# A change to a kernel

A Trainium2 kernel in Tile. Each change is traced through the code before it is run; then its result is given, and at the end why.

## The inputs

From the reference program:

~~~python
D_MODEL = 1024
BATCH = 1
SEQ = 1024
DEPTH = 2
DEC_BATCH = 8
DEC_SEQ = 1
PAST_LEN = 512
PAGE_SIZE = 128
N_MIXERS = 2
N_A_LAYERS = (DEPTH + 1) // 2
N_B_LAYERS = DEPTH // 2
CHUNK = 128
D_SGU = D_MODEL
SGU_GROUPS = 8
SGU_GROUP_DIM = D_SGU // SGU_GROUPS
N_HEADS = 8
HEAD_DIM = D_MODEL // N_HEADS
N_KV_HEADS = 2
KV_GROUP = N_HEADS // N_KV_HEADS
N_IDX_HEADS = 8
IDX_DIM = 64
TOPK_MAX = 256
Q_BLOCK = 128
Q_COLS = N_HEADS * HEAD_DIM
KV_COLS = N_KV_HEADS * HEAD_DIM
QI_COLS = N_IDX_HEADS * IDX_DIM
PROJ_B = Q_COLS + 2 * KV_COLS + QI_COLS + IDX_DIM + N_IDX_HEADS
D_FF = 2816
CONV_W = 3
ALPHA = (2 * DEPTH) ** 0.25
BETA = (8 * DEPTH) ** -0.25
LN_EPS = 1e-5
N_MOD = 6
kernel_name = 'hybrid_sgu_dsa_convglu_step'
~~~

The reference program's inputs, by name, type and shape:

~~~text
x_prompt: float32 [1, 1024, 1024]
x_sample: float32 [8, 1, 1024]
cache_k: float32 [1, 40, 128, 2, 128]
cache_v: float32 [1, 40, 128, 2, 128]
cache_kidx: float32 [1, 40, 128, 64]
state_conv: float32 [2, 8, 2, 2816]
page_table: int32 [8, 4]
c_prompt: float32 [1, 1024]
c_sample: float32 [8, 1024]
w_ada: float32 [2, 1024, 6144]
b_ada: float32 [2, 6144]
ln_g: float32 [2, 2, 1024]
ln_b: float32 [2, 2, 1024]
sgu_w_in: float32 [1, 1024, 2048]
sgu_b_in: float32 [1, 2048]
sgu_norm_g: float32 [1, 1024]
sgu_norm_b: float32 [1, 1024]
sgu_w_s: float32 [1, 8, 128, 128]
sgu_b_s: float32 [1, 8, 128]
sgu_w_out: float32 [1, 1024, 1024]
dsa_w_in: float32 [1, 1024, 2120]
dsa_w_out: float32 [1, 1024, 1024]
ffn_w_up: float32 [2, 1024, 5632]
ffn_conv_w: float32 [2, 3, 2816]
ffn_conv_b: float32 [2, 2816]
ffn_w_down: float32 [2, 2816, 1024]
~~~

## The kernel

This version passes the check below. Parts that the changes do not touch are left out, as marked.

~~~python
from collections import deque
from contextlib import ExitStack
import concourse.bass as bass
import concourse.tile as tile
from concourse import mybir
from concourse._compat import with_exitstack
F32 = mybir.dt.float32
F32R = mybir.dt.float32r
I32 = mybir.dt.int32
BF = mybir.dt.bfloat16
AF = mybir.ActivationFunctionType
OP = mybir.AluOpType
AX = mybir.AxisListType
D = 1024
KT = 8
NPT = 1024
NB = 8
T = NPT + NB
F = 2816
FT = 22
ALPHA = 4.0 ** 0.25
EPS = 1e-5
CH = [(0, 384), (384, 384), (768, 264)]
NEG = -1.0e30
BIG = 3.0e38
SCALE = 128 ** -0.5
KEEP_P = 256
KEEP_S = 128
NS = 513
SLOT = 1032
@with_exitstack
def hybrid_step(
    ctx: ExitStack, tc: tile.TileContext,
    x_prompt, x_sample, cache_k, cache_v, cache_kidx, state_conv, page_table, c_prompt, c_sample,
    w_ada, b_ada, ln_g, ln_b, sgu_w_in, sgu_b_in, sgu_norm_g, sgu_norm_b, sgu_w_s, sgu_b_s, sgu_w_out,
    dsa_w_in, dsa_w_out, ffn_w_up, ffn_conv_w, ffn_conv_b, ffn_w_down,
    y_prompt, y_sample, o_kp, o_vp, o_kip, o_ks, o_vs, o_kis, o_sgu, o_convp, o_convs,
):
    nc = tc.nc
    V, A, G, PE, SP = nc.vector, nc.scalar, nc.gpsimd, nc.tensor, nc.sync
    big = ctx.enter_context(tc.tile_pool(name="big", bufs=1))
    rpool = ctx.enter_context(tc.tile_pool(name="rp", bufs=1))
    tp = ctx.enter_context(tc.tile_pool(name="tp", bufs=1))
    wp = ctx.enter_context(tc.tile_pool(name="wp", bufs=4))
    raws = ctx.enter_context(tc.tile_pool(name="raws", bufs=3))
    sm = ctx.enter_context(tc.tile_pool(name="sm", bufs=1))
    dram = ctx.enter_context(tc.tile_pool(name="dram", bufs=1, space=bass.MemoryType.DRAM))
    psum = ctx.enter_context(tc.tile_pool(name="psum", bufs=4, space=bass.MemoryType.PSUM))
    if MANUAL:
        ctx.enter_context(tc.manual_schedule())
    BUFS = {"T": 13, "P": 2, "E": 2}
    def Tt(name, dt=F32, tag="T", n=SLOT):
        return tp.tile([128, n], dt, name=name, tag=tag, bufs=BUFS[tag])
    def bank(tag="A"):
        return psum.tile([128, 512], F32, name="ps" + tag, tag="ps" + tag)
    def mm(out, l, r, start, stop):
        PE.matmul(out, l, r, start=start, stop=stop)
    def mm3(out, w, x, first, last):
        mm(out, w[0], x[0], first, False)
        mm(out, w[0], x[1], False, False)
        mm(out, w[1], x[0], False, last)
    def mm3m(out, w, x, first, last):
        mm(out, w[0], x[0], first, False)
        mm(out, w[1], x[0], False, False)
        mm(out, w[0], x[1], False, last)
    def f(ap):
        return ap.bitcast(F32)
    def split(hi, lo, src, e_hi, e_lo):
        if e_hi == "A":
            A.activation(hi, src, AF.Copy)
        elif e_hi == "G":
            G.tensor_scalar(hi, src, 1.0, 0.0, op0=OP.mult, op1=OP.add)
        else:
            V.tensor_copy(hi, src)
        (V if e_lo == "V" else G).tensor_tensor(lo, src, f(hi), op=OP.subtract)
    def load_w(src, cols, pool=None, eng="GG"):
        n = KT * cols
        raw = raws.tile([128, SLOT], F32, name="raw", tag="raw")
        SP.dma_start(raw[:, :n].rearrange("p (k c) -> p k c", k=KT), src.rearrange("(k p) c -> p k c", p=128))
        if pool:
            hi, lo = Tt("whi", F32R, pool), Tt("wlo", F32R, pool)
        else:
            hi = wp.tile([128, SLOT], F32R, name="whi", tag="W")
            lo = wp.tile([128, SLOT], F32R, name="wlo", tag="W")
        split(hi[:, :n], lo[:, :n], raw[:, :n], eng[0], eng[1])
        return (hi[:, :n].rearrange("p (k c) -> p k c", k=KT), lo[:, :n].rearrange("p (k c) -> p k c", k=KT))
    def load_rows(src, pool=None, eng="GG"):
        raw = raws.tile([128, SLOT], F32, name="raw", tag="raw")
        SP.dma_start(raw[:, :1024], src)
        if pool:
            hi, lo = Tt("whi", F32R, pool), Tt("wlo", F32R, pool)
        else:
            hi = wp.tile([128, SLOT], F32R, name="whi", tag="W")
            lo = wp.tile([128, SLOT], F32R, name="wlo", tag="W")
        split(hi[:, :1024], lo[:, :1024], raw[:, :1024], eng[0], eng[1])
        return hi, lo
    Hh = big.tile([128, KT, T], F32R, name="Hh")
    Hl = big.tile([128, KT, T], F32R, name="Hl")
    def load_half(src, j, eng):
        raw = raws.tile([128, SLOT], F32, name="raw", tag="raw")
        SP.dma_start(raw[:, :512].rearrange("p (k c) -> p k c", k=4),
                     src[512 * j:512 * j + 512, :].rearrange("(k p) c -> p k c", p=128))
        w = wp.tile([128, SLOT], F32R, name="wh", tag="W")
        split(w[:, 0:512], w[:, 512:1024], raw[:, :512], eng[0], eng[1])
        return [w[:, 512 * i:512 * i + 512].rearrange("p (k c) -> p k c", k=4) for i in range(2)]
    fq = deque()
    def pump(n=1):
        for _ in range(n):
            if fq:
                fq.popleft()()
    def drain():
        while fq:
            fq.popleft()()
    def dense(w, cols, c, tag="A"):
        c0, n = CH[c]
        b = bank(tag)
        for k in range(KT):
            mm3(b[:cols, :n], (w[0][:, k, :cols], w[1][:, k, :cols]), (Hh[:, k, c0:c0 + n], Hl[:, k, c0:c0 + n]),
                k == 0, k == KT - 1)
        return b
    def dense_half(w, j, c, b):
        c0, n = CH[c]
        for k in range(4):
            mm3(b[:, :n], (w[0][:, k, :], w[1][:, k, :]), (Hh[:, 4 * j + k, c0:c0 + n], Hl[:, 4 * j + k, c0:c0 + n]),
                j == 0 and k == 0, j == 1 and k == 3)
    def blocks_of(c):
        return [[0, 1, 2], [3, 4, 5], [6, 7, 8]][c]
    def ntok(j):
        return 128 if j < 8 else 8
    ident = sm.tile([128, 128], F32, name="ident")
    V.memset(ident, 1.0)
    G.affine_select(out=ident, in_=ident, pattern=[[-1, 128]], compare_op=OP.is_equal, fill=0.0, base=0,
                    channel_multiplier=1)
    mhalf = sm.tile([128, 1], F32, name="mhalf")
    V.memset(mhalf, -0.5)
    def tr(out, in_):
        PE.transpose(out, in_, ident[:in_.shape[0], :in_.shape[0]])
# ... lines 138 to 141 left out
    SCT = sm.tile([128, KT, 32], F32, name="SCT", tag="x1")
# ... lines 143 to 147 left out
    MOD = [sm.tile([128, 48, 9], F32, name=f"MOD{l}") for l in range(2)]
# ... lines 149 to 159 left out
    PAR = sm.tile([128, NPAR], F32, name="PAR")
    def load_params():
        PROW = Tt("prow", tag="E")
# ... lines 163 to 176 left out
    def ada_round(L, r, mk):
        st = {}
        def step(k):
            if k == 0:
                st["b"] = bank("B")
            rw = [mk(), mk()]
            for half in range(2):
                SP.dma_start(rw[half][:, :1024],
                             w_ada[L, k * 128:(k + 1) * 128, 2048 * r + 1024 * half:2048 * r + 1024 * half + 1024])
            for g in range(4):
                PE.matmul(st["b"][32 * g:32 * g + 32, :512], SCT[:, k, :], rw[g // 2][:, (g % 2) * 512:(g % 2 + 1) * 512],
                          start=(k == 0), stop=(k == KT - 1), skip_group_check=True)
        def fin():
            S = mk()
            A.activation(S[:, :512], st["b"], AF.Copy)
            b2 = bank("B")
            for j in range(4):
                tr(b2[:, j * 128:(j + 1) * 128], S[:, j * 128:(j + 1) * 128])
            bb = PAR[:, pBADA + L * 48 + 16 * r:pBADA + L * 48 + 16 * r + 16].rearrange("p (g j) -> p g j", j=4)
            mo = MOD[L][:, 16 * r:16 * r + 16, :].rearrange("p (g j) c -> p g j c", j=4)
            src = b2.rearrange("p (j g c) -> p g j c", j=4, g=4)
            for g in range(4):
                V.tensor_tensor(mo[:, g], src[:, g, :, 0:9], bb[:, g].unsqueeze(2).to_broadcast([128, 4, 9]), op=OP.add)
        out = [lambda k=k: step(k) for k in range(KT)]
        out.append(fin)
        return out
    def rawmk():
        return raws.tile([128, SLOT], F32, name="raw", tag="raw")
    XT = {}
    def newR(name, dt=F32):
        return [rpool.tile([128, KT, CH[c][1]], dt, name=f"{name}{c}", tag=f"R{c}") for c in range(3)]
    R = newR("R")
    def fetch_x(c):
        for j in blocks_of(c):
            XT[j] = rawmk() if c == 0 else Tt("xt")
            SP.dma_start(XT[j][:ntok(j), :D],
                         x_prompt[0, j * 128:(j + 1) * 128, :] if j < 8 else x_sample.rearrange("b s d -> (b s) d"))
    def turn_x(c):
        for k in range(KT):
            b = bank("A")
            for i, j in enumerate(blocks_of(c)):
                tr(b[:, i * 128:i * 128 + ntok(j)], XT[j][:ntok(j), k * 128:(k + 1) * 128])
            if k % 2:
                V.tensor_copy(R[c][:, k, :], b[:, :CH[c][1]])
            else:
                A.activation(R[c][:, k, :], b[:, :CH[c][1]], AF.Copy)
    win = sgu_w_in[0]
    zorder = list(range(8, 16)) + list(range(8))
    pieces = {}
    def zload(i):
        if i < 16:
            m = zorder[i]
            pieces[i] = load_w(win[:, m * 128:(m + 1) * 128], 128, eng="AV" if i < 2 else "GG")
        elif i < 24:
            dt = i - 16
            pieces[i] = load_w(sgu_w_out[0][:, dt * 128:(dt + 1) * 128], 128, pool=[None, None, "T", "T", "T", "T", "T", "T"][dt])
    def mod(L, i):
        return MOD[L][:, 8 * i:8 * i + 8, :]
    def gates(L, i, name):
        gp = sm.tile([128, KT], F32, name=name, tag="gp")
        gs = sm.tile([128, KT, NB], F32, name=name + "s", tag="gs")
        V.tensor_scalar(gp, mod(L, i)[:, :, 0], 1.0, None, op0=OP.add)
        V.tensor_scalar(gs, mod(L, i)[:, :, 1:9], 1.0, None, op0=OP.add)
        return gp, gs
    def affine(L, i, lnix):
        Gp = sm.tile([128, KT], F32, name="Gp", tag="Gp")
        Bp = sm.tile([128, KT], F32, name="Bp", tag="Bp")
        Gs = sm.tile([128, KT, NB], F32, name="Gs", tag="Gs")
        Bs = sm.tile([128, KT, NB], F32, name="Bs", tag="Bs")
        ga = sm.tile([128, KT], F32, name="ga", tag="ga")
        ba = sm.tile([128, KT], F32, name="ba", tag="ba")
        V.tensor_scalar(Gp, mod(L, i + 1)[:, :, 0], 1.0, None, op0=OP.add)
        V.tensor_scalar(Gs, mod(L, i + 1)[:, :, 1:9], 1.0, None, op0=OP.add)
        if lnix is None:
            V.tensor_copy(Bp, mod(L, i)[:, :, 0])
            V.tensor_copy(Bs, mod(L, i)[:, :, 1:9])
        else:
            g = PAR[:, pLNG + 8 * lnix:pLNG + 8 * lnix + 8]
            bb = PAR[:, pLNB + 8 * lnix:pLNB + 8 * lnix + 8]
            V.tensor_tensor(Bp, Gp, bb, op=OP.mult)
            V.tensor_tensor(Bp, Bp, mod(L, i)[:, :, 0], op=OP.add)
            V.tensor_tensor(Gp, Gp, g, op=OP.mult)
            V.tensor_tensor(Bs, Gs, bb.unsqueeze(2).to_broadcast([128, KT, NB]), op=OP.mult)
            V.tensor_tensor(Bs, Bs, mod(L, i)[:, :, 1:9], op=OP.add)
            V.tensor_tensor(Gs, Gs, g.unsqueeze(2).to_broadcast([128, KT, NB]), op=OP.mult)
            V.tensor_scalar(ga, g, ALPHA, None, op0=OP.mult)
            V.tensor_scalar(ba, bb, ALPHA, None, op0=OP.mult)
        return Gp, Bp, Gs, Bs, ga, ba
    def apply(c, k, b, af, R, lo="G", big=False):
        Gp, Bp, Gs, Bs, ga, ba = af
        c0, n = CH[c]
        npr = min(n, NPT - c0)
        ht = Tt("ht") if big else sm.tile([128, 384], F32, name="ht", tag="ht", bufs=2)
        A.activation(Hh[:, k, c0:c0 + npr], b[:, :npr], AF.Identity, scale=Gp[:, k:k + 1], bias=Bp[:, k:k + 1])
        V.tensor_scalar(ht[:, :npr], b[:, :npr], Gp[:, k:k + 1], Bp[:, k:k + 1], op0=OP.mult, op1=OP.add)
        if n > npr:
            V.tensor_tensor(ht[:, npr:n], b[:, npr:n], Gs[:, k, :], op=OP.mult)
            V.tensor_tensor(ht[:, npr:n], ht[:, npr:n], Bs[:, k, :], op=OP.add)
            V.tensor_copy(Hh[:, k, c0 + npr:c0 + n], ht[:, npr:n])
        (V if lo == "V" else G).tensor_tensor(Hl[:, k, c0:c0 + n], ht[:, :n], f(Hh[:, k, c0:c0 + n]), op=OP.subtract)
        if R is not None:
            A.activation(R[c][:, k, :], b[:, :n], AF.Identity, scale=ga[:, k:k + 1], bias=ba[:, k:k + 1])
    def rstd_of(b0, b1, n):
        st = sm.tile([128, 2, 6], F32, name="st", tag="st", bufs=2)
        mv = sm.tile([128, 4], F32, name="mv", tag="mv", bufs=2)
        V.bn_stats(st[:n, 0, :], b0[:n, :512])
        V.bn_stats(st[:n, 1, :], b1[:n, :512])
        V.bn_aggr(mv[:n, 0:2], st[:n].rearrange("p a b -> p (a b)"))
        G.tensor_scalar(mv[:n, 1:2], mv[:n, 1:2], 1.0, EPS, op0=OP.mult, op1=OP.add)
        G.tensor_tensor(mv[:n, 2:3], mv[:n, 1:2], mhalf[:n], op=OP.pow)
        G.tensor_scalar(mv[:n, 3:4], mv[:n, 0:1], mv[:n, 2:3], -1.0, op0=OP.mult, op1=OP.mult)
        return mv[:n, 2:3], mv[:n, 3:4]
    def norm_block(src, j, nt, tag="B"):
        n = ntok(j)
        bb = [bank(tag), bank(tag)]
        for k in range(KT):
            tr(bb[k // 4][:n, (k % 4) * 128:(k % 4 + 1) * 128], src(k))
        rs, nm = rstd_of(bb[0], bb[1], n)
        for i in range(2):
            A.activation(nt[:n, i * 512:(i + 1) * 512], bb[i][:n, :512], AF.Identity, scale=rs, bias=nm)
    def rblock(R, j):
        o = j * 128 - CH[j // 3][0]
        return lambda k: R[j // 3][:, k, o:o + ntok(j)]
    def ln_steps(R, c, af, after=None, tag="B", tags="EP"):
        st = {}
        def t1(j):
            st[j] = rawmk() if j % 3 == 2 else Tt("n", tag=tags[j % 3])
            norm_block(rblock(R, j), j, st[j], tag)
        def t2(k):
            b = bank(tag)
            for i, j in enumerate(blocks_of(c)):
                tr(b[:, i * 128:i * 128 + ntok(j)], st[j][:ntok(j), k * 128:(k + 1) * 128])
            apply(c, k, b, af, R)
        out = [lambda j=j: t1(j) for j in blocks_of(c)] + [lambda k=k: t2(k) for k in range(KT)]
        if after:
            out.append(after)
        return out
    fetch_x(0)
    turn_x(0)
    first = ["T"] * 13 + ["P"] * 2 + ["W"]
    steps = ada_round(0, 0, lambda: wp.tile([128, SLOT], F32, name="adaw", tag="W") if first[0] == "W" else Tt("adaw", tag=first.pop(0)))
    for fn in steps[:8]:
        fn()
    zload(0)
    load_params()
    fetch_x(1)
    fetch_x(2)
    first[:] = ["E"]
    steps[8]()
    af = affine(0, 0, None)
    def first_h(c):
        for k in range(KT):
            apply(c, k, R[c][:, k, :], af, None, "GV"[k % 2])
    first_h(0)
    zload(1)
    wsT = Tt("wsT")
    C = Tt("C")
    wst = wsT[:, :1024].rearrange("p (g t) -> p g t", g=8)
    Cv = C[:, :1024].rearrange("p (g t) -> p g t", g=8)
    D8 = sm.tile([8, 8, 8], F32, name="D8", tag="x3")
    def sgu_consts():
        ws = Tt("ws")
        SP.dma_start(ws[:, :1024].rearrange("p (g s) -> p g s", g=8), sgu_w_s[0].rearrange("g t s -> t g s"))
        G.affine_select(out=ws[:, :1024].rearrange("p (g s) -> p g s", g=8), in_=ws[:, :1024].rearrange("p (g s) -> p g s", g=8),
                        pattern=[[0, 8], [-1, 128]], compare_op=OP.is_ge, fill=0.0, base=0, channel_multiplier=1)
        for i in range(2):
            b = bank("B")
            for g in range(4):
                tr(b[:, g * 128:(g + 1) * 128], ws[:, (4 * i + g) * 128:(4 * i + g + 1) * 128])
            A.activation(wsT[:, i * 512:(i + 1) * 512], b, AF.Copy)
        SP.dma_start(C[:, :1024], bass.AP(tensor=sgu_b_s.tensor, offset=sgu_b_s.offset, ap=[[0, 128], [1, 1024]]))
        ones = sm.tile([128, 128], F32, name="ones", tag="ht", bufs=2)
        V.memset(ones, 1.0)
        for i in range(2):
            b = bank("B")
            mm(b[:, :512], ones, wsT[:, i * 512:(i + 1) * 512], True, True)
            for g in range(4):
                V.scalar_tensor_tensor(Cv[:, 4 * i + g, :], b[:, g * 128:(g + 1) * 128], PAR[:, pSNB + 4 * i + g:pSNB + 4 * i + g + 1],
                                       Cv[:, 4 * i + g, :], op0=OP.mult, op1=OP.add)
        w00 = sm.tile([8, 8], F32, name="w00")
        SP.dma_start(w00, bass.AP(tensor=sgu_w_s.tensor, offset=sgu_w_s.offset, ap=[[0, 8], [128 * 128, 8]]),
# ... lines 358 to 360 left out
    PSC = [sm.tile([128, FT, NB], F32, name=f"PSC{l}") for l in range(2)]
    def conv_state(l):
# ... lines 363 to 373 left out
        def cw(j):
            return PAR[:, pCW + (l * 3 + j) * FT:pCW + (l * 3 + j + 1) * FT].unsqueeze(2).to_broadcast([128, FT, NB])
        t2 = s[:, 352:528].rearrange("p (f b) -> p f b", b=NB)
        V.tensor_tensor(PSC[l], sv[:, 0], cw(0), op=OP.mult)
        V.tensor_tensor(t2, sv[:, 1], cw(1), op=OP.mult)
        V.tensor_tensor(PSC[l], PSC[l], t2, op=OP.add)
        V.tensor_tensor(PSC[l], PSC[l], PAR[:, pCB + l * FT:pCB + (l + 1) * FT].unsqueeze(2).to_broadcast([128, FT, NB]),
                        op=OP.add)
        SP.dma_start(o_convs[l, :, 0, :], state_conv[l, :, 1, :])
    VT = [Tt(f"V{m}") if m < 2 else None for m in range(8)]
    def sgu_v(i, c):
        b = dense(pieces[i], 128, c)
        c0, n = CH[c]
        if VT[i] is None:
            VT[i] = Tt(f"V{i}")
        A.activation(VT[i][:, c0:c0 + n], b[:, :n], AF.Gelu_apprx_tanh, bias=PAR[:, pSBI + 8 + i:pSBI + 9 + i])
        G.tensor_scalar(R[c][:, i, :], R[c][:, i, :], ALPHA, 0.0, op0=OP.mult, op1=OP.add)
# ... lines 391 to 398 left out
    sgu_consts()
    conv_state(0)
    conv_state(1)
    fq.extend(ada_round(0, 1, lambda: Tt("adaw", tag="P")))
    for i in range(2, 8):
        for c in range(3):
            sgu_v(i, c)
            if (3 * i + c) % 2:
                pump(1)
        zload(i + 2)
    drain()
    def mix(j, nt):
        n = ntok(j)
        for i in range(2):
            b = bank("B")
            for g in range(4):
                rhs = wst[:, 4 * i + g, :] if j < 8 else D8[:, 4 * i + g, :]
                mm(b[:, g * 128:g * 128 + n], nt[:n, (4 * i + g) * 128:(4 * i + g + 1) * 128], rhs, True, True)
            for g in range(4):
                m = 4 * i + g
                cc = Cv[:, m, :] if j < 8 else Cv[:, m, 0:1].to_broadcast([128, 8])
                V.scalar_tensor_tensor(VT[m][:, j * 128:j * 128 + n], b[:, g * 128:g * 128 + n],
                                       PAR[:, pSNG + m:pSNG + m + 1], cc, op0=OP.mult, op1=OP.add)
    NT = {}
    def vnorm(j):
        NT[j] = Tt("n", tag="E")
        norm_block(lambda k: VT[k][:, j * 128:j * 128 + ntok(j)], j, NT[j])
    def vmix(j):
        if j == 8:
            g0, g1 = rawmk(), rawmk()
            SP.dma_start(g0[:8, :D], bass.AP(tensor=sgu_norm_g.tensor, offset=sgu_norm_g.offset, ap=[[0, 8], [1, 1024]]))
            SP.dma_start(g1[:8, :D], bass.AP(tensor=sgu_norm_b.tensor, offset=sgu_norm_b.offset, ap=[[0, 8], [1, 1024]]))
            G.tensor_tensor(g0[:8, :D], NT[j][:8, :1024], g0[:8, :D], op=OP.mult)
            G.tensor_tensor(g0[:8, :D], g0[:8, :D], g1[:8, :D], op=OP.add)
            SP.dma_start(o_sgu[0, :, 0, :], g0[:8, :D])
        mix(j, NT[j])
    for j in range(9):
        if j < 8:
            fq.append(lambda j=j: vnorm(j) if j == 0 else None)
        fq.append(lambda j=j: (vnorm(j + 1) if j < 8 else None, vmix(j)))
    U = {}
    def product(m, c):
        c0, n = CH[c]
        V.tensor_tensor(VT[m][:, c0:c0 + n], VT[m][:, c0:c0 + n], U[m][:, c0:c0 + n], op=OP.mult)
    for i in range(8, 16):
        m = i - 8
        U[m] = Tt("U", tag="PPTT"[m % 4])
        for c in range(3):
            b = dense(pieces[i], 128, c)
            c0, n = CH[c]
            A.activation(U[m][:, c0:c0 + n], b[:, :n], AF.Gelu_apprx_tanh, bias=PAR[:, pSBI + m:pSBI + 1 + m])
            pump(2 if i < 12 else 1)
            if i > 11:
                product(m, c)
            if i == 15:
                for k in range(8):
                    split(Hh[:, k, c0:c0 + n], Hl[:, k, c0:c0 + n], VT[k][:, c0:c0 + n], "A", "V")
        if i == 11:
            drain()
            for c in range(3):
                for k in range(4):
                    product(k, c)
            fq.extend(ada_round(0, 2, rawmk))
        zload(i + 2)
    drain()
    for i in range(18, 24):
        zload(i)
    gate = gates(0, 2, "g02")
    def accumulate(R, dt, c, b, gate):
        gp, gs = gate
        c0, n = CH[c]
        npr = min(n, NPT - c0)
        V.scalar_tensor_tensor(R[c][:, dt, :npr], b[:, :npr], gp[:, dt:dt + 1], R[c][:, dt, :npr], op0=OP.mult, op1=OP.add)
        if n > npr:
            t8 = sm.tile([128, 8], F32, name="t8", tag="t8", bufs=2)
            V.tensor_tensor(t8, b[:, npr:n], gs[:, dt, :], op=OP.mult)
            V.tensor_tensor(R[c][:, dt, npr:n], R[c][:, dt, npr:n], t8, op=OP.add)
    def out_proj(pcs, R, gate, af, after=None):
        for c in range(3):
            for dt in range(8):
                b = dense(pcs[dt], 128, c)
                accumulate(R, dt, c, b, gate)
                pump(2)
            fq.extend(ln_steps(R, c, af))
    af = affine(0, 3, 0)
    out_proj([pieces[16 + d] for d in range(8)], R, gate, af)
    def conv_glu(l, R, gate, tail_af, last, slow, prefetch=None):
        up = ffn_w_up[l]
        wl = {}
        def wload(i):
            ff, s = divmod(i, 3)
            if ff >= FT:
                return
            if s < 2:
                wl[ff, s] = load_w(up[:, s * F + ff * 128:s * F + (ff + 1) * 128], 128)
            else:
                wl[ff, s] = load_rows(ffn_w_down[l, ff * 128:(ff + 1) * 128, :], pool="T")
        alast = sm.tile([128, 10, FT], F32, name="alast", tag="x2")
        gg = {}
        dq = deque()
        def down(grp, c, dt):
            c0, n = CH[c]
            b = bank("B")
            for i, ff in enumerate(grp):
                w = wl[ff, 2]
                mm3(b[:, :n], [x[:, dt * 128:(dt + 1) * 128] for x in w], [x[:, c0:c0 + n] for x in gg[ff]],
                    i == 0, i == len(grp) - 1)
            accumulate(R, dt, c, b, gate)
        def dpump(n):
            for _ in range(n):
                if dq:
                    dq.popleft()()
        tick = [0]
        def background():
            pump(2)
            tick[0] += 1
            if slow and not fq and tick[0] % 4 == 0:
                slow.popleft()()
        for i in range(3):
            wload(i)
        for ff in range(FT):
            As, Cc = Tt("As", tag="E"), Tt("Cc", tag="P")
            gh, gl = Tt("gh", F32R), Tt("gl", F32R)
            gg[ff] = (gh, gl)
            w0, w1, w2 = (PAR[:, pCW + (l * 3 + j) * FT + ff:pCW + (l * 3 + j) * FT + ff + 1] for j in range(3))
            cb = PAR[:, pCB + l * FT + ff:pCB + l * FT + ff + 1]
            def gate_part(c):
                c0, n = CH[c]
                npr = min(n, NPT - c0)
                b = dense(wl[ff, 0], 128, c)
                A.activation(As[:, c0:c0 + n], b[:, :n], AF.Copy)
                A.activation(Cc[:, c0:c0 + npr], b[:, :npr], AF.Identity, scale=w2, bias=cb)
                if n > npr:
                    V.scalar_tensor_tensor(Cc[:, NPT:T], b[:, npr:n], w2, PSC[l][:, ff, :], op0=OP.mult, op1=OP.add)
                for d, w in ((1, w1), (2, w0)):
                    a0 = max(c0, d)
                    V.scalar_tensor_tensor(Cc[:, a0:c0 + npr], As[:, a0 - d:c0 + npr - d], w, Cc[:, a0:c0 + npr],
                                           op0=OP.mult, op1=OP.add)
                A.activation(Cc[:, c0:c0 + n], Cc[:, c0:c0 + n], AF.Gelu_apprx_tanh)
            def up_part(c):
                c0, n = CH[c]
                b = dense(wl[ff, 1], 128, c)
                V.tensor_tensor(Cc[:, c0:c0 + n], b[:, :n], Cc[:, c0:c0 + n], op=OP.mult)
                split(gh[:, c0:c0 + n], gl[:, c0:c0 + n], Cc[:, c0:c0 + n], "A", "V")
            order = ("a0", "a1", "a2", "u0", "u1", "u2") if ff else ("a0", "a1", "u0", "u1", "a2", "u2")
            for p in order:
                if ff == 0 and p == "a2":
                    drain()
                (gate_part if p[0] == "a" else up_part)(int(p[1]))
                dpump(4)
                background()
                if p == "a2":
                    wload(3 * ff + 3)
            wload(3 * ff + 4)
            wload(3 * ff + 5)
            A.activation(alast[:, :, ff], As[:, 1022:1032], AF.Copy)
            if ff < FT - 3:
                dq.extend(lambda c=c, dt=dt, ff=ff: down([ff], c, dt) for c in range(3) for dt in range(8))
        dpump(100)
        drain()
        while slow:
            slow.popleft()()
        if prefetch:
            prefetch()
        for c in range(3):
            for dt in range(8):
                down([FT - 3, FT - 2, FT - 1], c, dt)
                pump(2)
            if tail_af:
                fq.extend(ln_steps(R, c, tail_af, (lambda c=c: last(c)) if last else None, "A", "EE"))
            else:
                last(c)
        al = alast.rearrange("p t f -> p (t f)")
        b = bank("B")
        tr(b[:110, 0:128], al[:, 0:110])
        tr(b[:110, 128:256], al[:, 110:220])
        ao = Tt("ao")
        V.tensor_copy(ao[:110, :256], b[:110, :256])
        SP.dma_start(o_convp[l, 0].rearrange("j (f p) -> (j f) p", p=128), ao[0:44, 0:128])
        for s in range(NB):
            t = s + 2
            SP.dma_start(o_convs[l, s, 1].rearrange("(f p) -> f p", p=128),
                         ao[(t % 5) * 22:(t % 5) * 22 + 22, (t // 5) * 128:(t // 5 + 1) * 128])
    gate = gates(0, 5, "g05")
    slow = deque(x for r in range(3) for x in ada_round(1, r, rawmk))
    xsp = [dram.tile([128, KT, CH[c][1]], F32, name=f"xsp{c}") for c in range(3)]
    af_box = {}
    spilled = []
    def spill(c):
        SP.dma_start(xsp[c], R[c])
        spilled.append(c)
    class Lazy:
        def __iter__(self):
            if "v" not in af_box:
                af_box["v"] = affine(1, 0, 1)
            return iter(af_box["v"])
    dwin = dsa_w_in[0]
    dcols = [(2048, 72)] + [(1536 + 128 * i, 128) for i in range(4)] + [(1024 + 128 * i, 128) for i in range(4)] \
        + [(128 * i, 128) for i in range(8)]
    pcs = {}
    def dload(i):
        if i < len(dcols):
            o, n = dcols[i]
            pcs[i] = load_w(dwin[:, o:o + n], n, [None, None, "T", "T", "P"][i] if i < 5 else None, eng=QE if i >= 9 else "GG")
    conv_glu(0, R, gate, Lazy(), spill, slow, lambda: (dload(0), dload(1)))
    misc = Tt("misc")
    at = [0]
    def carve(n, p=128):
        v = misc[:p, at[0]:at[0] + n]
        at[0] += n
        return v
    cmin, m01, bits = carve(128), carve(256), carve(31).bitcast(I32)
    onec, rmask, rep, ET, PN = carve(1), carve(8), carve(128, 8), carve(128, 8), carve(128, 8)
    WI, OS8, WM = carve(64), carve(64), carve(8)
    QSI = sm.tile([64, 8, 32], F32, name="QSI", tag="x1")
    WI = WI.rearrange("p (b c) -> p b c", b=8)
    OS8 = OS8.rearrange("p (b c) -> p b c", b=8)
    V.memset(cmin, BIG)
    G.affine_select(out=cmin, in_=cmin, pattern=[[-1, 128]], compare_op=OP.is_ge, fill=-BIG, base=0, channel_multiplier=1)
    V.memset(m01[:, 0:128], 0.0)
    V.tensor_scalar(m01[:, 128:256], cmin, 0.0, NEG, op0=OP.is_lt, op1=OP.mult)
    V.memset(onec, 1.0)
    for i in range(31):
        V.memset(bits[:, i:i + 1], 1 << i)
    V.memset(rmask, 1.0)
    rv = rmask.rearrange("p (j e) -> p j e", e=2)
    G.affine_select(out=rv, in_=rv, pattern=[[-32, 4], [-8, 2]], compare_op=OP.is_ge, fill=0.0, base=0, channel_multiplier=1)
    G.affine_select(out=rv, in_=rv, pattern=[[32, 4], [8, 2]], compare_op=OP.is_ge, fill=0.0, base=7, channel_multiplier=-1)
    V.memset(rep, 0.0)
    rr = rep.rearrange("p (j e h) -> p j e h", e=4, h=8)
    V.memset(rr[:, :, 0:2, :], 1.0)
    for e in range(2):
        G.affine_select(out=rr[:, :, e, :], in_=rr[:, :, e, :], pattern=[[0, 4], [1, 8]], compare_op=OP.is_equal, fill=0.0, base=0,
                        channel_multiplier=-1)
    b = bank("B")
    tr(b[:8, 0:128], rmask)
    V.tensor_copy(ET, b[:8, 0:128])
    junk = Tt("junk", BF, n=2 * SLOT)
    junkV, junkA = junk[:, 0:1024], junk[:, 1024:2048]
    pidx = sm.tile([128, 8], I32, name="pidx")
    iop = sm.tile([128, 1], F32, name="iop")
    for g in range(4):
        SP.dma_start(pidx[32 * g:32 * g + 32, :], bass.AP(tensor=page_table.tensor, offset=page_table.offset + g, ap=[[0, 32], [4, 8]]),
                     allow_slow_non_contiguous=True)
        G.iota(iop[32 * g:32 * g + 32, :], pattern=[[0, 1]], base=0, channel_multiplier=1, allow_small_or_imprecise_dtypes=True)
    V.tensor_scalar(pidx, pidx, 32.0, iop, op0=OP.mult, op1=OP.add)
    ck = cache_k.rearrange("l n (q r) h d -> (l n q) (r h d)", r=4)
    cv = cache_v.rearrange("l n (q r) h d -> (l n q) (r h d)", r=4)
    cki = cache_kidx.rearrange("l n (q r) d -> (l n q) (r d)", r=4)
    def gather(dst, src, s):
        G.indirect_dma_start(out=dst, out_offset=None, in_=src,
                             in_offset=bass.IndirectOffsetOnAxis(ap=pidx[:, s:s + 1], axis=0))
    KW = Tt("KW")
    KIh, KIl = Tt("KIh", F32R), Tt("KIl", F32R)
    def ki_part(c):
        b = dense(pcs[0], 72, c, "B")
        c0, n = CH[c]
        npr = min(n, NPT - c0)
        A.activation(KIh[0:64, c0:c0 + npr], b[0:64, :npr], AF.Copy)
        V.tensor_copy(KIh[64:128, c0:c0 + npr], b[0:64, :npr])
        V.tensor_tensor(KIl[0:64, c0:c0 + npr], b[0:64, :npr], f(KIh[0:64, c0:c0 + npr]), op=OP.subtract)
        G.tensor_scalar(KIl[64:128, c0:c0 + npr], f(KIl[0:64, c0:c0 + npr]), 1.0, 0.0, op0=OP.mult, op1=OP.add)
        A.activation(KW[0:72, c0:c0 + n], b[0:72, :n], AF.Copy)
    kiT = sm.tile([64, 8], F32, name="kiT")
    kis = sm.tile([8, 64], F32, name="kis", tag="x3")
    wisT = sm.tile([8, 8], F32, name="wisT")
# ... lines 665 to 681 left out
    QI = newR("QI", F32R)
# ... lines 683 to 697 left out
    def S(b):
        if b not in Spk:
            Spk[b] = Tt(f"S{b}"), 0
            if b == 2:
                Spk[4] = Spk[2][0], 384
        t, o = Spk[b]
        return t[:, o:o + 128 * (b + 1)]
    def segs(w):
        return [(s, min(512, w - s)) for s in range(0, w, 512)]
    def idx_steps(b):
        def step(h, s, n):
            p = bank("A" if b < 6 else "B")
            q = QI[b // 3][:, h, (b % 3) * 128:(b % 3 + 1) * 128]
            mm(p[:, :n], q, KIh[:, s:s + n], True, False)
            mm(p[:, :n], q, KIl[:, s:s + n], False, True)
            rl = raws.tile([128, SLOT], F32, name="raw", tag="raw")
            A.activation(rl[:, :n], p[:, :n], AF.Relu, scale=0.125)
            if h == 0:
                V.tensor_scalar(S(b)[:, s:s + n], rl[:, :n], WI[:, b, h:h + 1], None, op0=OP.mult)
            else:
                V.scalar_tensor_tensor(S(b)[:, s:s + n], rl[:, :n], WI[:, b, h:h + 1], S(b)[:, s:s + n], op0=OP.mult, op1=OP.add)
        def diag():
            V.tensor_tensor(S(b)[:, b * 128:], S(b)[:, b * 128:], cmin, op=OP.min)
        return [lambda h=h, s=s, n=n: step(h, s, n) for h in range(8) for s, n in segs(128 * (b + 1))] + [diag]
    def search(name, items, eng):
        m = len(items)
        box = sm.tile([128, 9, m], F32, name="box" + name)
        cnt, acc, s, lim, sg = (box[:, i, :] for i in range(5))
        t, cand, bs, ng = (box[:, i, :].bitcast(I32) for i in range(5, 9))
        def bit(i):
            return bits[:, i:i + 1].to_broadcast([128, m])
        if eng == "V":
            def counts(c):
                for i, (_, x, n, W, K) in enumerate(items):
                    V.tensor_scalar(junkV[:n, :W], x, c if c == 0.0 else f(c[:n, i:i + 1]), 0.0, op0=OP.is_ge, op1=OP.add,
                                    accum_out=cnt[:n, i:i + 1])
# ... lines 734 to 753 left out
            def counts(c, scale):
                for i, (_, x, n, W, K) in enumerate(items):
                    A.activation(junkA[:n, :W], x, AF.Sign, bias=c if c == 0.0 else f(c[:n, i:i + 1]),
                                 scale=scale if scale == -1.0 else scale[:n, i:i + 1], accum_out=cnt[:n, i:i + 1])
# ... lines 758 to 801 left out
    def spin(nv, na):
        for e, n, width in (("V", nv, WV), ("A", na, WA)):
            for _ in range(n):
                for g in list(sq[e])[:width]:
                    if next(g, "end") == "end":
                        sq[e].remove(g)
    def ensure(key):
        while key not in done:
            spin(1, 1)
    def sample_scores():
        kc = [Tt("kc"), Tt("kc")]
        st = {}
        def load(h):
            for s in range(4 * h, 4 * h + 4):
                gather(kc[h][:, (s % 4) * 256:(s % 4 + 1) * 256], cki, s)
# ... lines 817 to 831 left out
        def end():
            SS = Spk[3][0][:, 512:1026]
# ... lines 834 to 852 left out
    t88 = sm.tile([8, 8], F32, name="t88")
    ready = set()
    def starts(key):
        ready.add(key)
        for name, eng, keys in PLAN:
            if key in keys and ready.issuperset(keys):
                items = [(k, S(k), 128, 128 * (k + 1), KEEP_P) if k != "s" else (k, Spk[3][0][:8, 512:512 + NS], 8, NS, KEEP_S)
                         for k in keys]
                sq[eng].append(search(name, items, eng))
# ... lines 862 to 881 left out
    VO = []
    knT = sm.tile([128, 2, 8], F32, name="knT")
    ksr, vsr = rawmk()[:8, :256], sm.tile([8, 256], F32, name="vsr", tag="x2")
    def kv_rows(kf, keep, srow, o_p, o_s):
        dst = []
        def go(i):
            if i % 2 == 0:
                dst.append(Tt("KO", tag="E") if keep is None else Tt("VO"))
                if keep is not None:
                    keep.append(dst[-1])
            b = bank("B")
            for j in range(2):
                for h in range(2):
                    tr(b[:, j * 256 + h * 128:j * 256 + (h + 1) * 128], kf[h][:, (2 * i + j) * 128:(2 * i + j + 1) * 128])
            A.activation(dst[i // 2][:, (i % 2) * 512:(i % 2 + 1) * 512], b, AF.Copy)
            if i % 2:
                SP.dma_start(o_p[0, 0, (i // 2) * 512:(i // 2 + 1) * 512].rearrange("(a p) h d -> p a (h d)", p=128),
                             dst[i // 2][:, :1024].rearrange("p (a c) -> p a c", a=4))
        def end():
            b = bank("B")
            for h in range(2):
                tr(b[:8, h * 128:(h + 1) * 128], kf[h][:, NPT:T])
            V.tensor_copy(srow, b[:8, :256])
            SP.dma_start(o_s[0, :, 0].rearrange("b h d -> b (h d)"), srow)
# ... lines 906 to 930 left out
    Q = newR("Q")
    def q_part(p, h, c, tag="A"):
        b = dense(pcs[p], 128, c, tag)
        A.activation(Q[c][:, h, :], b[:, :CH[c][1]], AF.Copy)
# ... lines 935 to 944 left out
        def load(n):
            if n < 16:
                i, j = seq[n]
                wt[n] = load_half(src[:, i * 128:(i + 1) * 128], j, QE)
        def unit(n):
            i, j = seq[n]
            for c in chunks:
                if j == 0:
                    bk[c] = bank("B")
                dense_half(wt[n], j, c, bk[c])
                if j == 1:
                    out(i, c, bk[c])
            load(n + depth)
# ... lines 958 to 962 left out
    def mask(b):
        return m01[:, 128:256] if b == 0 else (m01 if b == 1 else S(b))
    def qk_head(b, h):
        W = 128 * (b + 1)
# ... lines 967 to 973 left out
        if W <= 384 and h % 4 < 2:
            L = sm.tile([128, 384], F32, name="L", tag="ht", bufs=2)
        else:
            L = wp.tile([128, SLOT], F32, name="L", tag="W")
        Lt[b, h] = L
        mx = sm.tile([128, 4], F32, name="mx", tag="mx", bufs=8)
# ... lines 980 to 1010 left out
    def sample_attention():
        QSA = Tt("QSA")
# ... lines 1013 to 1019 left out
        L = QSA[:, 512:1025]
        KT2 = [Tt("kt")[:, :1024], Tt("kt")[:, :1024]]
        ms = sm.tile([128, 4], F32, name="ms")
        t8 = sm.tile([128, 8], F32, name="t8b")
        def keys(s):
            kc = Tt("kc", tag="E")
            gather(kc[:, :1024], ck, s)
            kt = st["kt", s] = KT2[s // 2 % 2]
            for v in range(2):
                b = bank("B")
                for r in range(4):
                    tr(b[:, r * 128:(r + 1) * 128], kc[:, r * 256 + v * 128:r * 256 + (v + 1) * 128])
                A.activation(kt[:, v * 512:(v + 1) * 512].rearrange("d (p r) -> d r p", r=4),
                             b.rearrange("d (r p) -> d r p", r=4), AF.Copy)
        def scores(ss):
            if "p" not in st:
                st["p"] = bank("A")
            for v in range(2):
                for s in ss:
                    r0, first = 32 * (s // 2), s % 2 == 0 and v == 0
                    PE.matmul(st["p"][r0:r0 + 32, :512], qsa[:, s, v, :], st["kt", s][:, v * 512:(v + 1) * 512], start=first, stop=False,
                              skip_group_check=True)
        def softmax():
            ensure("s")
            SS = Spk[3][0][:, 512:1026]
# ... lines 1045 to 1050 left out
            for j in range(4):
                PE.matmul(p[32 * j:32 * j + 32, :512], ET[:, 32 * j:32 * j + 32], SS[:8, :512], start=False, stop=True,
                          skip_group_check=True)
            pm = bank("B")
# ... lines 1055 to 1064 left out
        def transposed():
            b = bank("B")
            for r in range(4):
                tr(b[:, r * 128:(r + 1) * 128], L[:, r:512:4])
            st["PT"] = KT2[0]
            A.activation(st["PT"][:, :512], b, AF.Copy)
            V.tensor_scalar(t8, rmask, L[:, 512:513], None, op0=OP.mult)
            b = bank("B")
            tr(b[:8, :128], t8)
            V.tensor_copy(PN, b[:8, :128])
        def values(ss):
            if "o" not in st:
                st["o"] = bank("A")
            kc = {}
            for s in ss:
                kc[s] = Tt("kc", tag="E")
                gather(kc[s][:, :1024], cv, s)
            def od(s):
                r0 = 32 * (s % 4)
                return st["o"][r0:r0 + 32, (s // 4) * 256:(s // 4 + 1) * 256]
            for r in range(4):
                for s in ss:
                    PE.matmul(od(s), st["PT"][:, r * 128 + 32 * (s // 2):r * 128 + 32 * (s // 2) + 32], kc[s][:, r * 256:(r + 1) * 256],
                              start=(r == 0), stop=False, skip_group_check=True)
            for s in ss:
                PE.matmul(od(s), PN[:, 32 * (s // 2):32 * (s // 2) + 32], vsr, start=False, stop=True, skip_group_check=True)
        def end():
            OS = KT2[1]
            V.tensor_copy(OS[:, :512], st["o"])
            b = bank("B")
            for i in range(4):
                tr(b[:, i * 128:(i + 1) * 128], OS[:, i * 128:(i + 1) * 128])
            for i in range(4):
                bh, v = divmod(i, 2)
                for e in range(2):
                    src = b[:, i * 128:(i + 1) * 128].rearrange("p (j r) -> p j r", j=4)[:, e::2, 8 * e + 4 * v:8 * e + 4 * v + 4]
                    V.tensor_copy(OS8[:, 4 * v:4 * v + 4, 4 * bh + e:4 * bh + e + 3:2], src.rearrange("p j g -> p g j"))
            split(Hh[:, :, NPT:T], Hl[:, :, NPT:T], OS8, "A", "V")
        out = []
        for x in ((0, 2), (1, 3), (4, 6), (5, 7)):
            out += [lambda s=x[0]: keys(s), lambda s=x[1]: keys(s), lambda x=x: scores(x)]
        out += [softmax, transposed]
        out += [lambda x=x: values(x) for x in ((0, 1), (2, 3), (4, 5), (6, 7))]
        return out + [end]
    R1 = {}
    def reload(c):
        R1[c] = rpool.tile([128, KT, CH[c][1]], F32, name=f"R1{c}", tag=f"R{c}")
        SP.dma_start(R1[c], xsp[c])
    gate12 = gates(1, 2, "g12")
    af13 = affine(1, 3, 2)
    def start_out(c):
        start_units(dwo, (c,), lambda dt, c, b: accumulate(R1, dt, c, b, gate12), 1)
        units.append(lambda: fq.extend(ln_steps(R1, c, af13, tags="EE")))
    heads = [(b, h) for b in range(8) for h in range(8)]
    late = deque()
    for i, (b, h) in enumerate(heads):
        if h == 0 and b >= 2:
            ensure(b)
        if (b, h) == (3, 0):
            reload(0)
        if (b, h) == (6, 0):
            reload(1)
        if (b, h) == SAT:
            fq.extend(sample_attention())
        qk_head(b, h)
        late.append((b, h))
        spin(*SPIN[3])
        s, e = ((0, 24), (27, 48), (51, 64))[i // 24]
        if i >= s:
            for _ in range((i + 1 - s) * 17 // (e - s) - (i - s) * 17 // (e - s)):
                if units:
                    units.popleft()()
        if i >= 48:
            pump(2)
        while len(late) > LAG[b]:
            pv_head(*late.popleft())
        if i in (23, 47):
            while units:
                units.popleft()()
            start_out(i // 24)
    while late:
        pv_head(*late.popleft())
    reload(2)
    while units:
        units.popleft()()
        pump(2)
    wo = [load_w(dwo[:, i * 128:(i + 1) * 128], 128, "T" if i > 1 else None, "GV") for i in range(8)]
    drain()
    for i in range(8):
        accumulate(R1, i, 2, dense(wo[i], 128, 2), gate12)
    R = [R1[c] for c in range(3)]
    fq.extend(ln_steps(R, 2, af13))
    gate = gates(1, 5, "g15")
    gbt = {}
    def final(c):
        if c == 0:
            for i, src in enumerate((ln_g, ln_b)):
                gbt[i] = raws.tile([128, SLOT], F32, name="raw", tag="raw")
                SP.dma_start(gbt[i][:, :D], bass.AP(tensor=src.tensor, offset=src.offset + 3 * D, ap=[[0, 128], [1, D]]))
        def go(j):
            n = ntok(j)
            y = Tt("y")
            norm_block(rblock(R, j), j, y, "A")
            V.tensor_tensor(y[:n, :D], y[:n, :D], gbt[0][:n, :D], op=OP.mult)
            V.tensor_tensor(y[:n, :D], y[:n, :D], gbt[1][:n, :D], op=OP.add)
            if j < 8:
                SP.dma_start(y_prompt[0, j * 128:(j + 1) * 128, :], y[:, :D])
            else:
                SP.dma_start(y_sample[:, 0, :], y[:8, :D])
        for j in blocks_of(c):
            fq.append(lambda j=j: go(j))
    conv_glu(1, R, gate, None, final, None)
    drain()
MANUAL = False
PUMP = (3, 4, 4)
WV, WA = 2, 2
LAG = (3, 3, 3, 2, 2, 2, 2, 2)
SPIN = [(1, 1), (3, 3), (2, 2), (1, 1)]
SAT = (6, 0)
ORDER = [0, 1, 2, 3, 5, 7, 4, 6]
QP1 = [0, 1, 2, 3, 4, 5, 6, 7]
QP2 = [7, 6, 5, 4, 3, 2, 1, 0]
QE = "GV"
PLAN = [("V1", "V", (2, 4)), ("A1", "A", (3, 5)), ("V2", "V", (7,)), ("A2", "A", (6, "s"))]
_INS = ['x_prompt', 'x_sample', 'cache_k', 'cache_v', 'cache_kidx', 'state_conv', 'page_table', 'c_prompt', 'c_sample',
        'w_ada', 'b_ada', 'ln_g', 'ln_b', 'sgu_w_in', 'sgu_b_in', 'sgu_norm_g', 'sgu_norm_b', 'sgu_w_s', 'sgu_b_s', 'sgu_w_out',
        'dsa_w_in', 'dsa_w_out', 'ffn_w_up', 'ffn_conv_w', 'ffn_conv_b', 'ffn_w_down']
_OUTS = [(1, 1024, 1024), (8, 1, 1024), (1, 1, 1024, 2, 128), (1, 1, 1024, 2, 128), (1, 1, 1024, 64), (1, 8, 1, 2, 128),
         (1, 8, 1, 2, 128), (1, 8, 1, 64), (1, 8, 1, 1024), (2, 1, 2, 2816), (2, 8, 2, 2816)]
def kernel(**inputs):
    import numpy as _np
    import concourse.bacc as _bacc
    import concourse.tile as _tile
    from concourse.bass_utils import run_bass_kernel_spmd as _run
    nc = _bacc.Bacc("TRN2", target_bir_lowering=False, num_devices=1)
    arrays, args = {}, []
    for name in _INS:
        a = _np.ascontiguousarray(inputs[name])
        arrays[f"in_{name}_dram"] = a
        args.append(nc.dram_tensor(f"in_{name}_dram", a.shape, mybir.dt.from_np(a.dtype), kind="ExternalInput").ap())
    for i, shape in enumerate(_OUTS):
        args.append(nc.dram_tensor(f"out_{i}_dram", shape, F32, kind="ExternalOutput").ap())
    with _tile.TileContext(nc, schedule_with_timeline_sim=True) as tc:
        hybrid_step(tc, *args)
    r = _run(nc, [arrays], core_ids=[0])
    return tuple(r.results[0][f"out_{i}_dram"] for i in range(len(_OUTS)))
~~~

## The check

Each version is built for the chip and then run in the instruction-level simulator with its race detector on. The run must end, and the outputs must be finite and agree with the reference within bounds. A version can fail by a data race, a semaphore race, a deadlock, NaN or inf, wrong values, a read of memory that it has not written, or a refusal by the build. The simulator fills memory that was never written with NaN and refuses most reads of bytes that still belong to an earlier tile. Tile gives a tile its slot at its first write; tiles of one tag take their slots in the order in which the code first writes them, while other ready work may be reordered; a deadlock over slots is found when the kernel is built.

## Change 1, to the kernel above

~~~diff
--- before.py
+++ after.py
@@ -262,11 +262,11 @@
             V.tensor_scalar(ga, g, ALPHA, None, op0=OP.mult)
             V.tensor_scalar(ba, bb, ALPHA, None, op0=OP.mult)
         return Gp, Bp, Gs, Bs, ga, ba
-    def apply(c, k, b, af, R, lo="G", big=False):
+    def apply(c, k, b, af, R, lo="G"):
         Gp, Bp, Gs, Bs, ga, ba = af
         c0, n = CH[c]
         npr = min(n, NPT - c0)
-        ht = Tt("ht") if big else sm.tile([128, 384], F32, name="ht", tag="ht", bufs=2)
+        ht = sm.tile([128, 384], F32, name="ht", tag="ht", bufs=2)
         A.activation(Hh[:, k, c0:c0 + npr], b[:, :npr], AF.Identity, scale=Gp[:, k:k + 1], bias=Bp[:, k:k + 1])
         V.tensor_scalar(ht[:, :npr], b[:, :npr], Gp[:, k:k + 1], Bp[:, k:k + 1], op0=OP.mult, op1=OP.add)
         if n > npr:
@@ -484,6 +484,9 @@
     out_proj([pieces[16 + d] for d in range(8)], R, gate, af)
     def conv_glu(l, R, gate, tail_af, last, slow, prefetch=None):
         up = ffn_w_up[l]
+        keep = KEEP[l]
+        def last_t(ff):
+            return ff < FT - 1 or keep == 3
         wl = {}
         def wload(i):
             ff, s = divmod(i, 3)
@@ -492,7 +495,7 @@
             if s < 2:
                 wl[ff, s] = load_w(up[:, s * F + ff * 128:s * F + (ff + 1) * 128], 128)
             else:
-                wl[ff, s] = load_rows(ffn_w_down[l, ff * 128:(ff + 1) * 128, :], pool="T")
+                wl[ff, s] = load_rows(ffn_w_down[l, ff * 128:(ff + 1) * 128, :], pool="T" if last_t(ff) else None)
         alast = sm.tile([128, 10, FT], F32, name="alast", tag="x2")
         gg = {}
         dq = deque()
@@ -518,7 +521,7 @@
             wload(i)
         for ff in range(FT):
             As, Cc = Tt("As", tag="E"), Tt("Cc", tag="P")
-            gh, gl = Tt("gh", F32R), Tt("gl", F32R)
+            gh, gl = Tt("gh", F32R), Tt("gl", F32R, "T" if last_t(ff) else "P")
             gg[ff] = (gh, gl)
             w0, w1, w2 = (PAR[:, pCW + (l * 3 + j) * FT + ff:pCW + (l * 3 + j) * FT + ff + 1] for j in range(3))
             cb = PAR[:, pCB + l * FT + ff:pCB + l * FT + ff + 1]
@@ -552,7 +555,7 @@
             wload(3 * ff + 4)
             wload(3 * ff + 5)
             A.activation(alast[:, :, ff], As[:, 1022:1032], AF.Copy)
-            if ff < FT - 3:
+            if ff < FT - keep:
                 dq.extend(lambda c=c, dt=dt, ff=ff: down([ff], c, dt) for c in range(3) for dt in range(8))
         dpump(100)
         drain()
@@ -562,7 +565,7 @@
             prefetch()
         for c in range(3):
             for dt in range(8):
-                down([FT - 3, FT - 2, FT - 1], c, dt)
+                down(list(range(FT - keep, FT)), c, dt)
                 pump(2)
             if tail_af:
                 fq.extend(ln_steps(R, c, tail_af, (lambda c=c: last(c)) if last else None, "A", "EE"))
@@ -1163,10 +1166,12 @@
                 SP.dma_start(gbt[i][:, :D], bass.AP(tensor=src.tensor, offset=src.offset + 3 * D, ap=[[0, 128], [1, D]]))
         def go(j):
             n = ntok(j)
-            y = Tt("y")
-            norm_block(rblock(R, j), j, y, "A")
-            V.tensor_tensor(y[:n, :D], y[:n, :D], gbt[0][:n, :D], op=OP.mult)
-            V.tensor_tensor(y[:n, :D], y[:n, :D], gbt[1][:n, :D], op=OP.add)
+            y = Tt("y", tag="EPE"[j % 3])
+            norm_block(rblock(R, j), j, y, "B" if j in TB else "A")
+            for e, o in ((V, 0), (G, HY)):
+                w = HY if o == 0 else D - HY
+                e.tensor_tensor(y[:n, o:o + w], y[:n, o:o + w], gbt[0][:n, o:o + w], op=OP.mult)
+                e.tensor_tensor(y[:n, o:o + w], y[:n, o:o + w], gbt[1][:n, o:o + w], op=OP.add)
             if j < 8:
                 SP.dma_start(y_prompt[0, j * 128:(j + 1) * 128, :], y[:, :D])
             else:
@@ -1185,6 +1190,9 @@
 QP1 = [0, 1, 2, 3, 4, 5, 6, 7]
 QP2 = [7, 6, 5, 4, 3, 2, 1, 0]
 QE = "GV"
+HY = 640
+KEEP = (3, 4)
+TB = (1, 4, 7)
 PLAN = [("V1", "V", (2, 4)), ("A1", "A", (3, 5)), ("V2", "V", (7,)), ("A2", "A", (6, "s"))]
 _INS = ['x_prompt', 'x_sample', 'cache_k', 'cache_v', 'cache_kidx', 'state_conv', 'page_table', 'c_prompt', 'c_sample',
         'w_ada', 'b_ada', 'ln_g', 'ln_b', 'sgu_w_in', 'sgu_b_in', 'sgu_norm_g', 'sgu_norm_b', 'sgu_w_s', 'sgu_b_s', 'sgu_w_out',
~~~

### Trace

1. The hunks, in order.
 - `apply` loses `big`; `ht` always comes from `sm`, tag "ht", 2 buffers of 384 columns.
 - `conv_glu` gains `keep = KEEP[l]` and `last_t(ff)`.
 - `wload` sends the down rows of ff=21 to `pool=None`, so tag "W" (4 slots), when `keep` is not 3.
 - `gl` of that ff moves from "T" (13 slots) to "P" (2 slots).
 - The deferred-down threshold becomes `ff < FT - keep`.
 - The final `down` takes `range(FT - keep, FT)`.
 - `final.go` moves `y` from "T" to "EPE"[j % 3], uses PSUM tag "B" for j in `TB`, and splits scale and bias between V (columns 0:640) and G (640:1024).
 - Module constants `HY`, `KEEP` and `TB` are added.

2. `apply`. Printed callers are `apply(c, k, b, af, R)` in `ln_steps` and `apply(c, k, R[c][:, k, :], af, None, "GV"[k % 2])` in `first_h`. Neither passes `big`, so the default arm was already taken. The tile is unchanged.

3. Names. `KEEP`, `HY` and `TB` are module globals assigned before `kernel` calls `hybrid_step`, and no printed line binds them inside it. `KEEP[0]` is 3 and `KEEP[1]` is 4. For l=0, `keep == 3` makes `last_t` true for every ff, the threshold is 19 and the last group is [19, 20, 21]: identical to before. Only l=1 changes.

4. Coverage of ff in l=1. Deferred downs run for ff < 18, that is 0 to 17; the group is 18, 19, 20, 21. Each ff is summed exactly once. In `down`, `i == 0` starts the bank and `i == len(grp) - 1` = 3 stops it: 12 matmuls into one bank, one start and one stop. The sum is the same up to rounding.

5. Slots of T in l=1, by hand.
 - First trip: rows0 (2) from `wload(2)`, gh0 and gl0, then rows1 (2).
 - A middle trip, ff=10: rows9 and g9 are consumed by 24 downs, six `dpump(4)` calls, while rows10 and g10 are live. That makes 8 live, and rows11 is written at the end.
 - ff=18: the downs of 17 are all emitted, since 6 × 4 = 24, so everything older is released.
 - End of ff=20: rows and g for 18, 19 and 20 are 3 × 4 = 12 slots.
 - ff=21: `gh` is the thirteenth, `gl` is in P and the rows are in W.

 Total 13, exactly `BUFS["T"]`. Is a fourteenth wanted before the group ends? The next T write is `ao`, after all 24 group downs in code; `y` has left T. Older T tiles such as `wo` and those of the attention phase have their last accessors before or early in this phase. The 13 fit.

6. Slots of W at the tail. The order of first writes is a20, u20, a21, u21, r21, two tiles each. a21 is written after "a2" of ff=20 and takes a20's pair. u21, from `wload(3 * ff + 4)`, takes u20's pair after `up_part(2)`. r21, from `wload(65)` with divmod (21, 2), is written at the end of ff=20 but needs a21's pair, which is read only by `gate_part` of ff=21, later in the code. Can this make a cycle?
 - r21's split is "GG", so Pool holds both writes until PE finishes the a21 matmuls.
 - Those matmuls need the a21 splits, which stand earlier on Pool, and the u21 splits also precede r21.
 - `gate_part` and `up_part` use PE, A and V only: `split(..., "A", "V")`.
 - At ff=21 `dq` is empty (17 was the last extension) and `fq` was drained at ff=0, so no later Pool work feeds the a21 matmuls.
 - r21's raw DMA needs one of 3 raw slots; earlier raws are freed by splits standing before it on Pool.

 PE reaches the end of a21 without r21, the pair is released, and r21 is written. Its first reader is the group `down` after ff=21. No cycle arises even if each engine keeps code order.

7. Slots of P. The order is Cc19, Cc20, Cc21, gl21, y1, y4, y7. Cc21 takes Cc19's slot. gl21 is first written in `up_part(0)` of ff=21 and needs Cc20's slot, whose last reader is the split in `up_part(2)` of ff=20: earlier. So Cc21 and gl21 coexist in two slots. y1 comes in the c=1 loop and takes Cc21's slot after the last gelu product split. gl21 stays live until `down` for c=2, dt=7. y4 is pumped in the c=2 loop and can take only y1's slot, freed by y1's output DMA, which depends on nothing later. Therefore no waiting on gl21 closes a loop. `gl` as F32R of 1032 columns matches the slot size, and `x[:, c0:c0 + n]` reaches at most 1032.

8. Slots of E. As20 and As21 end with `A.activation(alast[:, :, ff], As[:, 1022:1032], AF.Copy)`, before any y. Then y0, y2, y3, y5, y6 and y8 rotate through two slots, each freed by its own DMA. `final` is used only with l=1, where `tail_af` is None, so no `ln_steps` competes in the tail.

9. PSUM. `norm_block(..., "B")` for j = 1, 4, 7 takes two of the four B banks. Their readers are `bn_stats` on V and two activations on A. Other B users are the group downs, whose reader is `accumulate` on V. Does block 1 wait on a later down? It reads R[0], finished by the 8 downs of c=0, while it is pumped after dt=0 of c=1. At most one running down plus two banks are wanted, and all readers stand behind their producers. Four of tag A and four of B still make 8 banks. The last group uses `tr(b[:110, 0:128], ...)` on B before the drained blocks 6 to 8, and that bank is freed by the copy into `ao`.

10. The split on `y`. For V, o=0, w=640; for G, o=640, w=1024−640=384. Together they cover 0:1024 without overlap. `y` and `gbt` are both SBUF; the Trainium skill's PSUM page forbids Pool any PSUM operand, and none appears here. The activations fill 0:512 and 512:1024, so every column read was written for the n partitions; V's range depends on both halves and G's on the second. Block 8 has n=8 and writes out `y[:8, :D]`; blocks 0 to 7 have all 128 rows. Could the second Pool op read stale bytes from the first? The Trainium skill's GPSIMD page makes that a risk only across partitions of different cores; here the same partitions are read, and Tile orders tracked dependencies. The output DMA overlaps both halves and so is ordered after both engines.

11. `gbt` takes two raw slots in `final(0)`, after the r21 split's code. The third slot suffices: no later raw tile appears in l=1. Writers of `gbt` are the two broadcast DMAs, ahead of all `go` calls.

12. Left-out lines (such as `pv_head`, `start_units`) are not touched by the diff; nothing here rests on them.

13. Weighing. The riskiest new access is r21 written into W slots still owned by a21 when its code is reached; what closes it is that `gate_part` of ff=21, the only reader of a21, has no Pool work, and that the a21 splits stand earlier on Pool. Next is the exact T count of 13, closed by `gl` going to P. No fault remains on the printed lines; the forecast is that the version passes.

Verdict before the run: it passes the check (chance of passing: 89 in 100).

### Result

The version passed the check.

## Why change 1 passed

A near version deadlocked:

~~~text
DeadlockException: Deadlock detected!
Tile y_25411 (needed by I-25430, InstActivation from kernel.py::296) is waiting for a slot of tag 'T' of pool 'tp' (bufs=13); all of that tag's slots are held by gh_24365, gh_24707, gh_24905, gh_25103, gl_24366, gl_24708, gl_24906, whi_24358, whi_24700, whi_24898, wlo_24359, wlo_24701, wlo_24899.
Tile mv_25489 (needed by I-25492, InstBNStatsAggregate from kernel.py::284) is waiting for a slot of tag 'mv' (without tag= or offset=, a tile's tag is its name) of pool 'sm' (bufs=2); all of that tag's slots are held by mv_25423, mv_25449.
[cut]
~~~

From that version to this one:

~~~diff
--- before.py
+++ after.py
@@ -485,4 +485,7 @@
     def conv_glu(l, R, gate, tail_af, last, slow, prefetch=None):
         up = ffn_w_up[l]
+        keep = KEEP[l]
+        def last_t(ff):
+            return ff < FT - 1 or keep == 3
         wl = {}
         def wload(i):
@@ -493,5 +496,5 @@
                 wl[ff, s] = load_w(up[:, s * F + ff * 128:s * F + (ff + 1) * 128], 128)
             else:
-                wl[ff, s] = load_rows(ffn_w_down[l, ff * 128:(ff + 1) * 128, :], pool="T" if ff < FT - 1 else None)
+                wl[ff, s] = load_rows(ffn_w_down[l, ff * 128:(ff + 1) * 128, :], pool="T" if last_t(ff) else None)
         alast = sm.tile([128, 10, FT], F32, name="alast", tag="x2")
         gg = {}
@@ -519,5 +522,5 @@
         for ff in range(FT):
             As, Cc = Tt("As", tag="E"), Tt("Cc", tag="P")
-            gh, gl = Tt("gh", F32R), Tt("gl", F32R, "T" if ff < FT - 1 else "P")
+            gh, gl = Tt("gh", F32R), Tt("gl", F32R, "T" if last_t(ff) else "P")
             gg[ff] = (gh, gl)
             w0, w1, w2 = (PAR[:, pCW + (l * 3 + j) * FT + ff:pCW + (l * 3 + j) * FT + ff + 1] for j in range(3))
@@ -553,5 +556,5 @@
             wload(3 * ff + 5)
             A.activation(alast[:, :, ff], As[:, 1022:1032], AF.Copy)
-            if ff < FT - 4:
+            if ff < FT - keep:
                 dq.extend(lambda c=c, dt=dt, ff=ff: down([ff], c, dt) for c in range(3) for dt in range(8))
         dpump(100)
@@ -563,5 +566,5 @@
         for c in range(3):
             for dt in range(8):
-                down([FT - 4, FT - 3, FT - 2, FT - 1], c, dt)
+                down(list(range(FT - keep, FT)), c, dt)
                 pump(2)
             if tail_af:
@@ -1164,5 +1167,5 @@
         def go(j):
             n = ntok(j)
-            y = Tt("y")
+            y = Tt("y", tag="EPE"[j % 3])
             norm_block(rblock(R, j), j, y, "B" if j in TB else "A")
             for e, o in ((V, 0), (G, HY)):
@@ -1189,4 +1192,5 @@
 QE = "GV"
 HY = 640
+KEEP = (3, 4)
 TB = (1, 4, 7)
 PLAN = [("V1", "V", (2, 4)), ("A1", "A", (3, 5)), ("V2", "V", (7,)), ("A2", "A", (6, "s"))]
~~~

The place most easily broken is tag "T" of `tp`, 13 slots, in the tail of layer 1. With `KEEP[1]` = 4, the group `down(list(range(FT - keep, FT)), c, dt)` keeps ff 18 to 21 alive through c=2. That is four `gh`, three `gl`, three `whi` and three `wlo`: 13. The blocks queued by `last(c)` are pumped between those downs, so no "T" slot is free for them. `y = Tt("y", tag="EPE"[j % 3])` keeps them out of "T".

The near version had `y = Tt("y")`. Its message shows y_25411 waiting for "T" with exactly those 13 holders, needed by an InstActivation, which fits the write of `nt` in `norm_block`. mv_25489 waiting for tag 'mv' likely follows from it. For layer 1 the other differing lines evaluate as in the near version; they restore the group of three in layer 0.

The kernel before the change also put `y` in "T", but its group of three held 12 slots and left one for `y`.

The deciding rule, from the code and the message: when all slots of its tag are held, a tile gets a slot only when an earlier holder of its tag is finished, and the build deadlocks when those holders finish only after work that itself waits, directly or not, for that tile; here these holders finish only after downs that stand later in the code.

On a chip. No chip run of this version is shown, and a pass in the simulator leaves that open.

The trace in hindsight. Step 5 decided it: 12 slots at the end of ff=20, `gh` of ff=21 the thirteenth, and "`y` has left T". Steps 7 and 8 then showed "P" and "E" turning over. The message's holders, 4 + 3 + 3 + 3 = 13, confirm the count. Step 5 only asserts that older "T" tiles are released in time; the printed lines support it, since every call of `pv_head` stands before `conv_glu(1, R, gate, None, final, None)` and `fq` then holds only `ln_steps`, and the pass settles it for the build. It also settles the doubts over r21 in "W" (step 6), gl21 in "P" (step 7) and the "B" banks (step 9) as far as the check goes.

To carry over. When a deferred group grows so that its tiles fill every slot of a tag until the group ends, check each tile first written between the group's steps and confirm it takes its slot from another tag whose holders finish earlier.
